# A change to a kernel

A Trainium2 kernel in raw Bass. Each change is traced through the code before it is run; then its result is given, and at the end why.

## The inputs

From the reference program:

~~~python
D_MODEL = 1024
BATCH = 1
SEQ = 512
DEPTH = 2
CHUNK = 64
D_MIX = D_MODEL
CONV_CH = D_MIX // 4
CONV_WIDTH = 31
HEAD_DIM = 64
N_Q_HEADS = (D_MIX // 2) // HEAD_DIM
N_KV_HEADS = 2
Q_PER_KV = N_Q_HEADS // N_KV_HEADS
ATTN_WIDTH = N_Q_HEADS * HEAD_DIM
KV_WIDTH = N_KV_HEADS * HEAD_DIM
WINDOW = 128
WINDOW_CHUNKS = WINDOW // CHUNK
ROPE_THETA = 500000.0
ROPE_DIM = HEAD_DIM // 4
GMLP_WIDTH = D_MIX // 4
GMLP_HEADS = 4
GMLP_HEAD_DIM = GMLP_WIDTH // GMLP_HEADS
GMLP_BLOCK = 128
OFF_CONV = 0
OFF_Q = OFF_CONV + 2 * CONV_CH
OFF_K = OFF_Q + ATTN_WIDTH
OFF_V = OFF_K + KV_WIDTH
OFF_GMLP = OFF_V + KV_WIDTH
D_IN = OFF_GMLP + 2 * GMLP_WIDTH
N_EXPERTS = 16
N_GROUPS = 4
EXPERTS_PER_GROUP = N_EXPERTS // N_GROUPS
TOP_K = 2
D_EXPERT = D_MODEL // 2
LN_EPS = 1e-5
DN_ALPHA = (2 * DEPTH) ** 0.25
DN_BETA = (8 * DEPTH) ** -0.25
kernel_name = 'hybrid_conv_swa_gmlp_moe_block'
_drawn_inputs = setup_inputs
def setup_inputs(seed: int = 0) -> dict:
    key = jax.random.key(seed)
    ks = jax.random.split(key, 24)
    f32 = jnp.float32
    def nrm(k, shape, scale):
        return jax.random.normal(k, shape, f32) * scale
    return {
        'x': nrm(ks[0], (BATCH, SEQ, D_MODEL), 1.0),
        'w_in': nrm(ks[1], (DEPTH, D_MODEL, D_IN), D_MODEL ** -0.5),
        'b_in': nrm(ks[2], (DEPTH, D_IN), 0.02),
        'conv_w': nrm(ks[3], (DEPTH, CONV_WIDTH, CONV_CH), CONV_WIDTH ** -0.5),
        'conv_b': nrm(ks[4], (DEPTH, CONV_CH), 0.02),
        'conv_ln_g': 1.0 + nrm(ks[5], (DEPTH, CONV_CH), 0.02),
        'conv_ln_b': nrm(ks[6], (DEPTH, CONV_CH), 0.02),
        'attn_sinks': nrm(ks[7], (DEPTH, N_Q_HEADS), 0.5),
        'gmlp_ln_g': 1.0 + nrm(ks[8], (DEPTH, GMLP_WIDTH), 0.02),
        'gmlp_ln_b': nrm(ks[9], (DEPTH, GMLP_WIDTH), 0.02),
        'gmlp_w_s': nrm(ks[10], (DEPTH, GMLP_HEADS, GMLP_BLOCK, GMLP_BLOCK), GMLP_BLOCK ** -0.5),
        'gmlp_b_s': 1.0 + nrm(ks[11], (DEPTH, GMLP_HEADS, GMLP_BLOCK), 0.02),
        'w_out': nrm(ks[12], (DEPTH, D_MIX, D_MODEL), (D_MIX ** -0.5) * DN_BETA),
        'b_out': nrm(ks[13], (DEPTH, D_MODEL), 0.02),
        'ln_mix_g': 1.0 + nrm(ks[14], (DEPTH, D_MODEL), 0.02),
        'ln_mix_b': nrm(ks[15], (DEPTH, D_MODEL), 0.02),
        'w_router': nrm(ks[16], (D_MODEL, N_EXPERTS), D_MODEL ** -0.5),
        'router_bias': nrm(ks[17], (N_EXPERTS,), 0.01),
        'exp_w_gate': nrm(ks[18], (DEPTH, N_EXPERTS, D_MODEL, D_EXPERT), D_MODEL ** -0.5),
        'exp_w_up': nrm(ks[19], (DEPTH, N_EXPERTS, D_MODEL, D_EXPERT), D_MODEL ** -0.5),
        'exp_w_down': nrm(ks[20], (DEPTH, N_EXPERTS, D_EXPERT, D_MODEL), (D_EXPERT ** -0.5) * DN_BETA),
        'ln_ffn_g': 1.0 + nrm(ks[21], (DEPTH, D_MODEL), 0.02),
        'ln_ffn_b': nrm(ks[22], (DEPTH, D_MODEL), 0.02),
    }
def setup_inputs(seed=0):
    import zlib
    import numpy as np
    out = dict(_drawn_inputs(seed))
    spreads = {}
    factors = {'conv_b': 3.059,
     'conv_ln_g': 4.06,
     'conv_ln_b': 5.261,
     'attn_sinks': 29.626,
     'gmlp_ln_g': 5.831,
     'gmlp_ln_b': 7.469,
     'gmlp_b_s': 5.387}
    for name, (base, spread) in spreads.items():
        noise = np.random.default_rng([zlib.crc32(name.encode()), seed]).standard_normal(out[name].shape)
        drawn = base * np.exp(spread * noise) if base else spread * noise
        out[name] = __import__('jax').numpy.asarray(drawn.astype(out[name].dtype))
    for name, factor in factors.items():
        out[name] = (out[name] * factor).astype(out[name].dtype)
    return out
~~~

## The kernel

This version passes the check below. Parts that the changes do not touch are left out, as marked.

~~~python
from contextlib import ExitStack
import numpy as np
import concourse.bass as bass
from concourse import mybir
F32 = mybir.dt.float32
BF16 = mybir.dt.bfloat16
I32 = mybir.dt.int32
F32R = mybir.dt.float32r
ALU = mybir.AluOpType
ACT = mybir.ActivationFunctionType
AX = mybir.AxisListType
P = 128
D = 1024
KD = D // P
T = 512
TT = T // P
DEPTH = 2
# ... lines 18 to 27 left out
E = 16
# ... lines 29 to 33 left out
ALPHA = (2 * DEPTH) ** 0.25
PIECE = 256
NPIECE = D_IN // PIECE
MAXCH = 48
# ... lines 38 to 40 left out
K_ID, K_IOTA, K_KE, K_KG, K_DEST = 0, 128, 256, 272, 276
NCONST = 284
# ... lines 43 to 47 left out
PIECES = NPIECE + 4
PIECE_FREE = {3: 3, 4: 4, 5: 6, 6: 8, 7: 10, 8: 12, 9: 14}
HALVES = 6
SLOTS = 3
POOL_HALF = 5
def build(nc, a):
    ctx = ExitStack()
    with ctx:
        def sem(name):
            return ctx.enter_context(nc.semaphore(name))
# ... lines 58 to 60 left out
        wh = [sb(f"wh{i}", [P, 2048], F32R) for i in range(SLOTS)]
        wl = [sb(f"wl{i}", [P, 2048], F32R) for i in range(SLOTS)]
        xTh = sb("xTh", [P, KD * T], F32R)
        xTl = sb("xTl", [P, KD * T], F32R)
        xtok = sb("xtok", [P, TT, D])
# ... lines 66 to 69 left out
        xg, ysb, sg = moemem[:, 0:1024], moemem[:, 1024:2048], moemem[:, 2048:2560]
# ... lines 71 to 73 left out
        rows3 = slot[0][0][:, 0:3072].rearrange("p (r n) -> p r n", r=3)
# ... lines 75 to 78 left out
        ycomb = [slot[0][1 + i // 2][:, 2048 * (i % 2):2048 * (i % 2) + 2048].rearrange("p (r n) -> p r n", r=2)
# ... lines 80 to 84 left out
        wraw = [slot[1][0][:, 2048 * i:2048 * i + 2048] for i in range(2)]
# ... lines 86 to 96 left out
        cst = sb("cst", [P, NCONST])
        col = sb("col", [P, NCOL])
        wr = sb("wr", [P, KD, E])
        ident = cst[:, K_ID:K_ID + P]
# ... lines 101 to 104 left out
        small = sb("small", [P, 160])
        startf = sb("startf", [P, DEPTH, E + 1])
        starti = sb("starti", [P, DEPTH * (E + 1)], I32)
        toki = sb("toki", [P, MAXCH], I32)
        dsti = sb("dsti", [P, MAXCH], I32)
        gatef = sb("gatef", [P, MAXCH])
# ... lines 111 to 114 left out
        eps = small[:, 0:1]
        mhalf = small[:, 1:5]
        bn6 = small[:, 8:20]
        mv = small[:, 20:28]
# ... lines 119 to 124 stand in the diff
        lg, ex, sel, smk, key, oh1, oh2, kk = (
            scr[:, 64 * i:64 * i + 64].rearrange("p (j e) -> p j e", j=TT) for i in range(8))
        pr = scr[:, 512:608].rearrange("p (g m) -> p g m", m=6)
# ... lines 128 to 135 left out
        tabf = scr[:, 752:752 + MAXCH]
        tab2 = scr[:, 800:800 + MAXCH]
        hotA = scr[:, 1024:2048].rearrange("p (q s) -> p q s", q=8)
        lgT = scr[0:E, 1024:1536]
        hotB = scr[:, 2048:2048 + 8 * 2 * MAXCH].rearrange("p (q v c) -> p q v c", q=8, v=2)
        wrp = [x[:, 0:KD * E].rearrange("p (k e) -> p k e", k=KD) for x in (wh[0], wl[0])]
        bank = [ctx.enter_context(nc.psum_tensor(f"bank{i}", [P, 512], F32)) for i in range(8)]
        x1d = [nc.dram_tensor(f"x1_rows{l}", [T, D], F32, kind="Internal").ap() for l in range(DEPTH)]
        yd = [nc.dram_tensor(f"y_rows{l}", [2 * T, D], F32, kind="Internal").ap() for l in range(DEPTH)]
        const_in, ones_set = sem("const_in"), sem("ones_set")
        col_in, mixc_in, row_in, gm_in = sem("col_in"), sem("mixc_in"), sem("row_in"), sem("gm_in")
        xT_in = [sem(f"xT_in{i}") for i in range(4)]
        xtok_in, wr_in = sem("xtok_in"), sem("wr_in")
        wraw_in = [sem(f"wraw_in{i}") for i in range(2)]
        rows_in = sem("rows_in")
        wexp_in = [[sem(f"{n}_in{r}") for n in ("gate", "up", "down")] for r in range(2)]
        dve_chain, pool_chain = sem("dve_chain"), sem("pool_chain")
        xT_high, xT_low = sem("xT_high"), sem("xT_low")
        piece_high, piece_low, last_low = sem("piece_high"), sem("piece_low"), sem("last_low")
        proj_done = sem("proj_done")
        proj_act, proj_dve = sem("proj_act"), sem("proj_dve")
        sig_set, glu_read, rot_done, rot_used = sem("sig_set"), sem("glu_read"), sem("rot_done"), sem("rot_used")
        odd_taps, odd_copied, conv_acc, mean_done, cen_set, sq_set, var_done, cvar_set, crs_set, diag_set, spread_done = (
            sem(n) for n in ("odd_taps", "odd_copied", "conv_acc", "mean_done", "cen_set", "sq_set", "var_done",
                             "cvar_set", "crs_set", "diag_set", "spread_done"))
        conv_norm, conv_raw, conv_high, conv_low = (
            sem(n) for n in ("conv_norm", "conv_raw", "conv_high", "conv_low"))
        v_turned, v_set, voff_in = sem("v_turned"), sem("v_set"), sem("voff_in")
        gv_turned, gvar_set, grstd_set, gvh_set, gvn_set, gm_done, gm_raw, gm_high, gm_low = (
            sem(n) for n in ("gv_turned", "gvar_set", "grstd_set", "gvh_set", "gvn_set", "gm_done",
                             "gm_raw", "gm_high", "gm_low"))
        ws_zeroed = sem("ws_zeroed")
        mask_set, s_done, s_max, p_done, pn_done, pt_done, pt_act, pt_dve, o_done, o_high, o_low = (
            sem(n) for n in ("mask_set", "s_done", "s_max", "p_done", "pn_done", "pt_done", "pt_act", "pt_dve",
                             "o_done", "o_high", "o_low"))
        xb_done, op_quarter, op_half, op_done = sem("xb_done"), sem("op_quarter"), sem("op_half"), sem("op_done")
        ln_var, ln_rstd, ln_norm, ln_scaled, ln_out = (
            sem(n) for n in ("ln_var", "ln_rstd", "ln_norm", "ln_scaled", "ln_out"))
        x1_stored, tr_done, tr_high, tr_low = sem("x1_stored"), sem("tr_done"), sem("tr_high"), sem("tr_low")
        wr_high, wr_low = sem("wr_high"), sem("wr_low")
        lgT_done, lgT_set = sem("lgT_done"), sem("lgT_set")
        lg_done, rt_sub, rt_exp, rt_sel, rk_done, rt_hot, tab_done, tab_set = (
            sem(n) for n in ("lg_done", "rt_sub", "rt_exp", "rt_sel", "rk_done", "rt_hot", "tab_done", "tab_set"))
        idx_set, gathered, dst_set = sem("idx_set"), sem("gathered"), sem("dst_set")
        gather_sent, scatter_sent = sem("gather_sent"), sem("scatter_sent")
        cur_set, scattered = sem("cur_set"), sem("scattered")
        xg_turned, xgT_high, xgT_low = sem("xg_turned"), sem("xgT_high"), sem("xgT_low")
        half_high, half_low, half_low_pool, half_used = (
            sem(n) for n in ("half_high", "half_low", "half_low_pool", "half_used"))
        split_done = [sem(f"{n}_split") for n in ("gate", "up", "down")]
        he_first = sem("he_first")
# ... lines 187 to 193 stand in the diff
            return eng.value_load(starti[0:1, bass.ds(l * (E + 1) + e, 1)], min_val=0, max_val=MAXCH - 1)
        def chunk_loops(eng, l, body):
            with eng.Fori(0, E // 2) as pair:
                starts = [first_chunk(eng, l, 2 * pair + r) for r in range(2)]
                for r in range(2):
                    if r == 1:
                        starts.append(first_chunk(eng, l, 2 * pair + 2))
# ... lines 201 to 207 stand in the diff
            return c * HALVES + (2 * (piece + 1) + SLOTS - HALVES * back)
        def lows_done(c, i):
            return c * (HALVES - 1) + (i + 1 if i < POOL_HALF else i)
        @block.sync
        def _(sp):
# ... lines 213 to 222 left out
            def load_piece(l, q):
                n = PIECES * l + q
# ... lines 225 to 229 left out
                dst = wraw[n % 2].rearrange("p (k n) -> p k n", n=src.shape[2])
                sp.dma_start(dst, src).then_inc(wraw_in[n % 2], 16)
            def load_expert(l, e, r, piece):
                w = a[("exp_w_gate", "exp_w_up", "exp_w_down")[piece]]
                k = KF if piece == 2 else KD
# ... lines 235 to 248 stand in the diff
                    sp.dma_start(xraw[:, 0:2, :], a["x_t"][0:256, :].rearrange("(k p) t -> p k t", p=P))\
                      .then_inc(xT_in[0], 16)
# ... lines 251 to 255 left out
                    sp.dma_start(cst[:, :], a["const"]).then_inc(const_in, 16)
                    mix_params(l)
                else:
                    sp.dma_start(col[:, :], a["cols"][l]).then_inc(col_in, 16)
# ... lines 260 to 271 stand in the diff
                sp.wait_ge(s_done, TT * (l + 1))
                sp.wait_ge(gm_done, 2 * (l + 1))
                sp.dma_start(rows3, a["rows_mix"][l].partition_broadcast(P)).then_inc(rows_in, 16)
# ... lines 275 to 282 left out
                sp.wait_ge(last_low, l + 1)
                sp.wait_ge(piece_low, (PIECES - 1) * (l + 1))
                load_expert(l, 1, 1, 0)
                sp.wait_ge(ln_out, TT * (2 * l + 1))
                load_expert(l, 0, 0, 0)
                sp.wait_ge(tab_set, l + 1)
                sp.wait_ge(xg_turned, first_chunk(sp, l, 0) * 2 + 2 * (l + 1))
                load_expert(l, 1, 1, 2)
                with sp.Fori(1, E // 2) as pair:
                    for r in range(2):
                        e = 2 * pair + r
                        done = first_chunk(sp, l, e - 1)
                        for piece in range(3):
                            sp.wait_ge(split_done[piece], done)
                            load_expert(l, e, r, piece)
                sp.wait_ge(split_done[0], first_chunk(sp, l, E - 1))
                sp.dma_start(rows3[:, 0:2, :], a["rows_ffn"][l].partition_broadcast(P)).then_inc(rows_in, 16)
                if l + 1 == DEPTH:
                    load_choices(l)
            for j in range(TT):
                sp.wait_ge(ln_out, TT * (2 * DEPTH - 1) + j + 1)
                sp.dma_start(a["out"][P * j:P * j + P, :], xtok[:, j, :]).then_inc(out_stored, 16)
            sp.wait_ge(out_stored, 16 * TT)
        @block.tensor
        def _(pe):
            def product(out, xs, ws, first, last):
                for n, (i, k) in enumerate(((0, 0), (1, 0), (0, 1))):
                    mm = pe.matmul(out, xs[i], ws[k], start=(first and n == 0), stop=(last and n == 2))
                return mm
            def project(l):
                task = [0]
                def channels(q, m, part=None):
                    t = task[0]
                    c = slice(0, T) if part is None else slice(T // 2 * part, T // 2 * part + T // 2)
                    if t >= 4 and t - 2 in PROJ_ACT:
                        pe.wait_ge(proj_act, l * len(PROJ_ACT) + PROJ_ACT.index(t - 2) + 1)
# ... lines 319 to 325 stand in the diff
                            pe.wait_ge(xT_low, k // 2 + 1)
                        mm = product(bank[t if t < 4 else t % 2][:, c], [w[i][:, k, P * m:P * m + P] for i in range(2)],
# ... lines 328 to 343 left out
                else:
# ... lines 345 to 347 left out
                    for part in range(2):
                        task[0] = 0
                        pe.wait_ge(tr_low, 2 * TT * q + 4 * (part + 1))
# ... lines 351 to 382 left out
            def turn_values(l):
                if l == 0:
                    pe.wait_ge(const_in, 16)
                pe.wait_ge(proj_act, l * len(PROJ_ACT) + PROJ_ACT.index(9) + 1)
# ... lines 387 to 390 left out
            def turn_gates(l):
                pe.wait_ge(proj_act, l * len(PROJ_ACT) + PROJ_ACT.index(11) + 1)
# ... lines 393 to 460 left out
            def spatial(l, m):
# ... lines 462 to 466 left out
                for j in range(TT):
                    for g in range(2):
                        h = 2 * m + g
                        mm = pe.matmul(bank[2][64 * g:64 * g + 64, P * j:P * j + P], gv[:, j, 64 * h:64 * h + 64],
# ... lines 471 to 477 stand in the diff
                    q = NPIECE + 2 * n + k // 4
                    if k % 4 == 0 and q < PIECES - 1:
                        pe.wait_ge(piece_low, (PIECES - 1) * l + q + 1)
                    elif k % 4 == 0:
                        pe.wait_ge(last_low, l + 1)
# ... lines 483 to 496 left out
            def out_second(l):
# ... lines 498 to 500 left out
                for j in range(TT):
                    out_rows(l, 1, j, 0, KD).then_inc(op_done, 1)
                    if j >= 2:
# ... lines 504 to 511 stand in the diff
                mm.then_inc(tr_done, 1)
            def logits(l):
                pe.wait_ge(tr_low, 2 * TT * (2 * l + 1))
# ... lines 515 to 520 left out
                for j in range(TT):
                    mm = pe.transpose(bank[1][:, E * j:E * j + E], lgT[:, P * j:P * j + P], ident[0:E, 0:E])
# ... lines 523 to 552 left out
            def widen(c, i):
                piece, _, s = halves(i)
# ... lines 555 to 566 left out
                mm.then_inc(half_used, 1)
            def narrow(l, c, i):
# ... lines 569 to 583 left out
                mm.then_inc(half_used, 1)
            def chunk(l, c):
# ... lines 586 to 594 left out
                turn_gathered(c + 1, l, 1)
                pe.wait_ge(he_set, c + 2)
                turn_hidden(1)
# ... lines 598 to 603 stand in the diff
                attend(l, 0)
                turn_probs(l, 1)
                scores(l, 3)
# ... lines 607 to 622 left out
                pe.wait_ge(tab_set, l + 1)
                pe.sem_inc(he_turned, 2)
                for i in range(2):
# ... lines 626 to 631 stand in the diff
                return col[:, C_BIN + i:C_BIN + i + 1]
            def tile(l, t):
                act.wait_ge(proj_done, PROJ * l + t + 1)
                return bank[t if t < 4 else t % 2][:, :]
            def piece(l, q):
                n = PIECES * l + q
                act.wait_ge(wraw_in[n % 2], 16 * (n // 2 + 1))
                if q in PIECE_FREE:
# ... lines 640 to 646 stand in the diff
                    for i in range(4):
                        act.wait_ge(xT_in[i], 16)
                        act.activation(xparts[0][:, 2 * i:2 * i + 2, :], xraw[:, 2 * i:2 * i + 2, :], ACT.Copy)\
                           .then_inc(xT_high, 1)
                    piece(l, 1)
                act.wait_ge(col_in, 16 * (l + 1))
                for m in range(2):
                    if l == 0 and m == 1:
                        piece(l, 2)
# ... lines 656 to 659 left out
                piece(l, 3)
                for m in range(4):
                    if m == 0:
                        piece(l, 4)
# ... lines 664 to 693 left out
            def odd_copy(l, m):
                act.wait_ge(odd_taps, 2 * l + m + 1)
                act.activation(cv[:, m, :], bank[7 - 4 * m][:, :], ACT.Copy).then_inc(odd_copied, 1)
# ... lines 697 to 705 left out
            def conv_split(l):
                act.wait_ge(proj_done, PROJ * (l + 1))
                for m in range(2):
                    act.wait_ge(conv_raw, 2 * l + m + 1)
                    act.activation(xparts[0][:, m, :], cv[:, m, :], ACT.Copy).then_inc(conv_high, 1)
            def gm_split(l, m):
                act.wait_ge(gm_raw, 2 * l + m + 1)
                act.activation(xparts[0][:, 6 + m, :], gmr[:, m, :], ACT.Copy).then_inc(gm_high, 1)
# ... lines 714 to 731 left out
            def heads_high(l, b):
                n = TT * l + b
                act.wait_ge(o_done, n + 1)
                act.activation(xparts[0][:, 2:6, P * b:P * b + P].rearrange("p m (c q) -> p m c q", c=2),
                               bank[3][:, :].rearrange("p (c m q) -> p m c q", c=2, m=4), ACT.Copy).then_inc(o_high, 1)
            def columns_high(q, j):
                act.wait_ge(tr_done, TT * q + j + 1)
                for i in range(2):
                    act.activation(xparts[0][:, 4 * i:4 * i + 4, P * j:P * j + P],
                                   turned(q, j, i)[:, :].rearrange("p (k t) -> p k t", k=4), ACT.Copy)\
                       .then_inc(tr_high, 1)
            def scaled(q, j):
                act.wait_ge(ln_rstd, TT * q + j + 1)
                act.wait_ge(ln_norm, TT * q + j + 1)
                act.activation(xtok[:, j, :], xtok[:, j, :], ACT.Copy, scale=rstd[:, j:j + 1]).then_inc(ln_scaled, 1)
# ... lines 747 to 751 left out
            def result(c, l, back):
                act.wait_ge(half_used, halves_done(c, 2, back))
                act.wait_ge(cur_set, c + (l + 2 - back))
                act.activation(ysb[:, 0:512], bank[5][:, :], ACT.Copy, scale=gate_cur[:, :])
                act.activation(ysb[:, 512:1024], bank[6][:, :], ACT.Copy, scale=gate_cur[:, :]).then_inc(y_set, 1)
            def half_high_part(c, i, l, pair, r):
# ... lines 758 to 760 left out
                act.wait_ge(half_used, c * HALVES + (i + 1))
                act.activation(wh[s][:, :], slot[r][p][:, cols], ACT.Copy).then_inc(half_high, 1)
            def gathered_high(c, l, i):
                act.wait_ge(xg_turned, c * 2 + (2 * l + 1 + i))
                act.activation(xgT[0][:, 4 * i:4 * i + 4, :], bank[2 + i][:, :].rearrange("p (k t) -> p k t", k=4),
                               ACT.Copy).then_inc(xgT_high, 1)
            def chunk(l, c, pair, r):
                act.wait_ge(half_used, halves_done(c, 1, 1))
# ... lines 769 to 778 left out
                act.wait_ge(half_used, halves_done(c, 0))
                act.wait_ge(he_turned, c * 2 + 2 * (l + 1))
                act.activation(sg, bank[0][:, :], ACT.Silu).then_inc(sg_set, 1)
                half_high_part(c, 5, l, pair, r)
            act.sem_inc(sg_set, 1)
            for l in range(DEPTH):
# ... lines 785 to 794 left out
                piece(l, PIECES - 1)
                scaled(2 * l, 0)
                scaled(2 * l, 1)
                columns_high(2 * l, 0)
                scaled(2 * l, 2)
                act.wait_ge(op_done, TT * (l + 1))
                act.wait_ge(wr_in, 16)
                act.activation(wrp[0], wr[:, :, :], ACT.Copy).then_inc(wr_high, 1)
                for j in range(1, TT):
                    columns_high(2 * l, j)
                act.activation(idle[:, :], eps, ACT.Exp)
                act.wait_ge(lgT_done, l + 1)
                act.activation(lgT, bank[0][0:E, :], ACT.Copy).then_inc(lgT_set, 1)
# ... lines 808 to 810 left out
                act.wait_ge(tab_set, l + 1)
                chunk_loops(act, l, lambda c, pair, r: chunk(l, c, pair, r))
# ... lines 813 to 825 stand in the diff
            def link(x):
                chain[0] += 1
                x.then_inc(dve_chain, 1)
                dve.wait_ge(dve_chain, chain[0])
            def norm_stats(src, j, halves):
                for i, s in enumerate(src):
                    link(dve.bn_stats(bn6[:, 6 * i:6 * i + 6], s))
                link(dve.bn_aggr(mv[:, 2 * j:2 * j + 2], bn6[:, 0:6 * halves]))
            def low(out, src, high):
                return dve.tensor_tensor(out, src, high.bitcast(F32), ALU.subtract)
            def rope(l, n, x):
                dve.wait_ge(rot_done, 5 * l + n + 1)
                dve.wait_ge(mixc_in, 16 * (l + 1))
                link(dve.tensor_tensor(tmp[:, 0:T], bank[4 + n % 2][:, :], sinT, ALU.mult))
                link(dve.tensor_tensor(x, x, cosT, ALU.mult))
                link(dve.tensor_tensor(x, x, tmp[:, 0:T], ALU.add))
# ... lines 842 to 866 left out
            def join_taps(l, m):
                dve.wait_ge(odd_copied, 2 * l + m + 1)
                dve.tensor_tensor(cv[:, m, :], bank[6 - 4 * m][:, :], cv[:, m, :], ALU.add).then_inc(conv_acc, 1)
# ... lines 870 to 881 left out
            def softmax_norm(l, b):
# ... lines 883 to 887 left out
                dve.tensor_tensor(Pm[i], Pm[i], ssum[i].unsqueeze(2).broadcast_to([P, NQ, P]), ALU.mult).then_inc(pn_done, 1)
# ... lines 889 to 894 left out
            def gmlp(l, m):
# ... lines 896 to 898 left out
                link(dve.tensor_tensor(gmr[:, m, :].rearrange("p (j i) -> p j i", j=TT), ps, bc, ALU.add))
                dve.tensor_tensor(gmr[:, m, :], gmr[:, m, :], u[:, m, :], ALU.mult).then_inc(gm_raw, 1)
            def conv_lows(l):
                for m in range(2):
                    dve.wait_ge(conv_high, 2 * l + m + 1)
                    low(xparts[1][:, m, :], cv[:, m, :], xparts[0][:, m, :]).then_inc(conv_low, 1)
            def gm_lows(l, m):
                dve.wait_ge(gm_high, 2 * l + m + 1)
                low(xparts[1][:, 6 + m, :], gmr[:, m, :], xparts[0][:, 6 + m, :]).then_inc(gm_low, 1)
            def heads_low(l, b):
                dve.wait_ge(o_high, TT * l + b + 1)
                h, w = (x[:, 2:6, P * b:P * b + P].rearrange("p m (c q) -> p m c q", c=2) for x in xparts)
                low(w, bank[3][:, :].rearrange("p (c m q) -> p m c q", c=2, m=4), h).then_inc(o_low, 1)
            def columns_low(q, j):
                for i in range(2):
                    dve.wait_ge(tr_high, 2 * (TT * q + j) + i + 1)
                    h, w = (x[:, 4 * i:4 * i + 4, P * j:P * j + P] for x in xparts)
                    low(w, turned(q, j, i)[:, :].rearrange("p (k t) -> p k t", k=4), h).then_inc(tr_low, 1)
# ... lines 917 to 934 stand in the diff
                    link(dve.bn_aggr(mv[:, 2 * j:2 * j + 2], bnm[j]))
                link(dve.tensor_scalar(ve[:, j:j + 1], mv[:, 2 * j + 1:2 * j + 2], EPS, None, ALU.add))
                dve.sem_inc(ln_var, 1)
            def add_mix(l, j, n):
                x = xtok[:, j, 512 * n:512 * n + 512]
                link(dve.tensor_tensor(x, x, bank[4 * n + j][:, :], ALU.add))
                link(dve.bn_stats(bnm[j][:, 6 * n:6 * n + 6], x))
            def norm_out(l, j, ffn):
                q = TT * (2 * l + ffn) + j
                dve.wait_ge(ln_rstd, q + 1)
                dve.wait_ge(ln_norm, q + 1)
# ... lines 946 to 963 stand in the diff
                dve.wait_ge(lg_done, l + 1)
                ps = bank[1][:, 0:TT * E].rearrange("p (j e) -> p j e", j=TT)
                top, tot, s1, s2, m1, m2 = r4
                link(dve.tensor_reduce(top, ps, AX.X, ALU.max))
                link(dve.tensor_tensor(lg, ps, bc3(top, E), ALU.subtract))
                dve.sem_inc(rt_sub, 1)
                dve.wait_ge(rt_exp, l + 1)
                link(dve.tensor_reduce(tot, ex, AX.X, ALU.add))
                link(dve.reciprocal(tot, tot))
                link(dve.tensor_tensor(ex, ex, bc3(tot, E), ALU.mult))
                rb = col[:, C_RB:C_RB + E].unsqueeze(1).broadcast_to([P, TT, E])
                link(dve.tensor_tensor(sel, ex, rb, ALU.add))
                s4 = sel.rearrange("p j (g m) -> p (j g) m", g=G)
                dve.tensor_tensor(pr[:, :, 0:3], s4[:, :, 0:3], s4[:, :, 1:4], ALU.add)
                dve.tensor_tensor(pr[:, :, 3:5], s4[:, :, 0:2], s4[:, :, 2:4], ALU.add)
                link(dve.tensor_tensor(pr[:, :, 5:6], s4[:, :, 0:1], s4[:, :, 3:4], ALU.add))
                link(dve.tensor_reduce(gsc.rearrange("p j g -> p (j g)"), pr, AX.X, ALU.max))
                def first_max(hot, vals, keys, width, m):
                    link(dve.tensor_reduce(m, vals, AX.X, ALU.max))
                    link(dve.tensor_tensor(hot, vals, bc3(m, width), ALU.is_equal))
# ... lines 984 to 1030 left out
                iota = cst[:, K_IOTA:K_IOTA + P]
# ... lines 1032 to 1046 left out
            def hidden(c):
                dve.wait_ge(half_used, halves_done(c, 1))
                dve.wait_ge(sg_set, c + 2)
                dve.tensor_tensor(sg[:, 0:256], bank[1][:, 0:256], sg[:, 0:256], ALU.mult).then_inc(he_first, 1)
                dve.tensor_tensor(sg[:, 256:512], bank[1][:, 256:512], sg[:, 256:512], ALU.mult).then_inc(he_set, 1)
# ... lines 1052 to 1055 left out
            def half_low_part(c, i, r):
                p, cols, s = halves(i)
                dve.wait_ge(half_high, c * HALVES + (i + 1))
                low(wl[s][:, :], slot[r][p][:, cols], wh[s][:, :]).then_inc(half_low, 1)
                if i in (1, 3):
                    dve.wait_ge(half_low, lows_done(c, i))
                    dve.sem_inc(split_done[p], 1)
# ... lines 1063 to 1080 left out
            dve.wait_ge(piece_high, 1)
            low(wl[0][:, :], wraw[0], wh[0][:, :]).then_inc(piece_low, 1)
# ... lines 1083 to 1086 left out
            for l in range(DEPTH):
# ... lines 1088 to 1114 left out
                for m in range(2):
                    dve.tensor_tensor(cv[:, m, :], cv[:, m, :], bank[7][:, :], ALU.subtract).then_inc(cen_set, 1)
# ... lines 1117 to 1120 left out
                dve.tensor_scalar(cve, bank[7][:, 0:TT], EPS, None, ALU.add).then_inc(cvar_set, 1)
# ... lines 1122 to 1138 left out
                for m in range(2):
                    dve.tensor_tensor(cv[:, m, :], cv[:, m, :], bank[7][:, :], ALU.mult).then_inc(conv_norm, 1)
# ... lines 1141 to 1153 left out
                gmlp(l, 1)
                gm_lows(l, 1)
                copy_turned(l, 3)
# ... lines 1157 to 1168 stand in the diff
                    columns_low(2 * l, j)
                route(l)
                chunk_loops(dve, l, lambda c, pair, r: chunk(l, c, pair, r))
# ... lines 1172 to 1183 stand in the diff
            def link(x):
                chain[0] += 1
                x.then_inc(pool_chain, 1)
                pool.wait_ge(pool_chain, chain[0])
# ... lines 1188 to 1210 stand in the diff
                    pool.wait_ge(piece_low, (PIECES - 1) * (l + 1) + 2)
                    piece_lows(l + 1, 2)
            def store(to, q, j):
                pool.wait_ge(ln_out, TT * q + j + 1)
                return pool.dma_start(to[P * j:P * j + P, :], xtok[:, j, :])
            def gather(c, l):
                pool.tensor_copy(gather_idx[:, :], toki[:, bass.ds(c, 1)]).then_inc(idx_set, 1)
                pool.wait_ge(idx_set, c + (l + 1))
                pool.sem_inc(gather_sent, 1)
                pool.indirect_dma_start(xg, None, x1d[l], bass.IndirectOffsetOnAxis(ap=gather_idx[:, :], axis=0),
                                        bounds_check=T - 1, oob_is_err=False).then_inc(gathered, 16)
            def scatter(c, l, back):
                pool.wait_ge(dst_set, c + (l + 2 - back))
                pool.wait_ge(y_set, c + (l + 2 - back))
                pool.sem_inc(scatter_sent, 1)
                pool.indirect_dma_start(yd[l], bass.IndirectOffsetOnAxis(ap=scatter_idx[:, :], axis=0), ysb, None,
                                        bounds_check=2 * T - 1, oob_is_err=False).then_inc(scattered, 16)
            def chunk(l, c, r):
# ... lines 1229 to 1231 left out
                scatter(c, l, 1)
                p, cols, s = halves(POOL_HALF)
                pool.wait_ge(half_high, c * HALVES + (POOL_HALF + 1))
                pool.tensor_tensor(wl[s][:, :], slot[r][p][:, cols], wh[s][:, :].bitcast(F32), ALU.subtract)\
                    .then_inc(half_low_pool, 1)
# ... lines 1237 to 1243 stand in the diff
            for l in range(DEPTH):
                if l == 0:
                    pool.wait_ge(piece_low, 1)
# ... lines 1247 to 1257 left out
                for j in range(TT):
                    link(pool.tensor_scalar(xtok[:, j, :], xtok[:, j, :], ALPHA, None, ALU.mult))
# ... lines 1260 to 1265 left out
                for i, op in ((0, ALU.mult), (1, ALU.add)):
# ... lines 1267 to 1270 left out
                pool.wait_ge(rows_in, 32 * l + 16)
                for j in range(TT):
# ... lines 1273 to 1284 stand in the diff
    m = np.zeros((P, NMIX), np.float32)
    p = np.arange(P)
    half = ROPE // 2
    c[:, K_ID:K_ID + P] = np.eye(P)
    c[:, K_IOTA:K_IOTA + P] = p[None, :]
# ... lines 1290 to 1346 left out
~~~

## The check

Each version is built for the chip and then run in the instruction-level simulator with its race detector on. The run must end, and the outputs must be finite and agree with the reference within bounds. A version can fail by a data race, a semaphore race, a deadlock, NaN or inf, wrong values, a read of memory that it has not written, or a refusal by the build. The simulator fills memory that was never written with NaN and refuses most reads of bytes that still belong to an earlier tile.

## Change 1, to the kernel above

~~~diff
--- before.py
+++ after.py
@@ -119,6 +119,8 @@
         ve = small[:, 28:32]
         rstd = small[:, 32:36]
         cve, crs = small[:, 36:40], small[:, 40:44]
+        last_tok = small[:, 44:45]
+        last_hot = sg
         bnm = [small[:, 112 + 12 * j:124 + 12 * j] for j in range(TT)]
         smax, snmax, ses, ssum = ([small[:, 48 + 32 * b + 8 * i:56 + 32 * b + 8 * i] for b in range(2)]
                                   for i in range(4))
@@ -187,7 +189,8 @@
         sg_set, he_set, he_turned, heT_high, heT_low, y_set = (
             sem(n) for n in ("sg_set", "he_set", "he_turned", "heT_high", "heT_low", "y_set"))
         y_in = [sem(f"y_in{i}") for i in range(TT)]
-        y_joined = [sem(f"y_joined{i}") for i in range(1, TT)]
+        y_joined = [sem(f"y_joined{i}") for i in range(2, TT)]
+        y_zeroed, xc_set, last_set, y_added = sem("y_zeroed"), sem("xc_set"), sem("last_set"), sem("y_added")
         out_stored = sem("out_stored")
         block = ctx.enter_context(nc.Block())
         def first_chunk(eng, l, e):
@@ -201,7 +204,9 @@
                     with eng.Fori(starts[r], starts[r + 1]) as c:
                         body(c, pair, r)
         def turned(q, j, i):
-            return bank[4 + 2 * (j % 2) + i] if q % 2 else bank[4 * i + j]
+            return bank[2 * j + i] if q % 2 else bank[4 * i + j]
+        def shifted(l, ffn):
+            return (0, 2) if ffn and l + 1 < DEPTH else (0, 1, 2)
         def halves(i):
             return i // 2, slice(2048 * (i % 2), 2048 * (i % 2) + 2048), i % SLOTS
         def halves_done(c, piece, back=0):
@@ -235,14 +240,19 @@
                 sp.dma_start(slot[r][piece][:, :].rearrange("p (k n) -> p k n", k=k), w[bass.ds(l * E + e, 1), :, :]
                              .rearrange("o (k p) n -> p (o k) n", p=P)).then_inc(wexp_in[r][piece], 16)
             def load_choices(l):
-                end = first_chunk(sp, l, E)
-                sp.wait_ge(split_done[1], end)
-                sp.wait_ge(split_done[2], end)
-                sp.wait_ge(scattered, (end + (l + 1)) * 16)
+                last, end = first_chunk(sp, l, E - 1), first_chunk(sp, l, E)
+                sp.wait_ge(scattered, end * 16)
+                sp.wait_ge(split_done[1], last)
+                sp.wait_ge(split_done[2], last)
                 y = yd[l].rearrange("(r j p) n -> j p r n", r=2, p=P)
                 for j in range(TT):
-                    n = 1 if j else 2
+                    n = 1 if j >= 2 else 2
                     sp.dma_start(ycomb[j][:, 0:n, :], y[j][:, 0:n, :]).then_inc(y_in[j], 16)
+            def zero_choices():
+                sp.wait_ge(pool_chain, 1)
+                for l in range(DEPTH):
+                    for r in range(8):
+                        sp.dma_start(yd[l][P * r:P * r + P, :], xg).then_inc(y_zeroed, 16)
             for l in range(DEPTH):
                 if l == 0:
                     load_piece(l, 0)
@@ -260,12 +270,14 @@
                     sp.wait_ge(split_done[0], first_chunk(sp, l - 1, E))
                     load_piece(l, 0)
                     load_piece(l, 1)
+                    load_choices(l - 1)
                     sp.wait_ge(split_done[2], first_chunk(sp, l - 1, E))
                     mix_params(l)
-                    load_choices(l - 1)
                 for q in range(2, PIECES):
                     sp.wait_ge(piece_low, (PIECES - 1) * l + q - 1)
                     load_piece(l, q)
+                    if q == 9 and l == 0:
+                        zero_choices()
                     if q == 4 and l == 0:
                         sp.dma_start(wr[:, :, :], a["w_router"].rearrange("(k p) e -> p k e", p=P)).then_inc(wr_in, 16)
                         sp.dma_start(xtok[:, :, :], a["x"].rearrange("(j p) n -> p j n", p=P)).then_inc(xtok_in, 16)
@@ -319,7 +331,7 @@
                     elif t >= 4:
                         pe.wait_ge(proj_dve, l * len(PROJ_DVE) + PROJ_DVE.index(t - 2) + 1)
                     pe.wait_ge(piece_low, (PIECES - 1) * l + q + 1)
-                    n = (PIECES * l + q) % SLOTS
+                    n = ((PIECES + 1) * l + q) % SLOTS
                     w = [x[:, :].rearrange("p (k n) -> p k n", k=KD) for x in (wh[n], wl[n])]
                     for k in range(KD):
                         if l == 0 and t == 0 and k % 2 == 0:
@@ -471,7 +483,7 @@
                                        wsT[:, h, :], start=True, stop=True)
                 mm.then_inc(gm_done, 1)
             def out_weights(l, q):
-                s = (PIECES * l + q) % SLOTS
+                s = ((PIECES + 1) * l + q) % SLOTS
                 return [x[:, :].rearrange("p (k n) -> p k n", k=4) for x in (wh[s], wl[s])]
             def out_rows(l, n, j, lo, hi):
                 for k in range(lo, hi):
@@ -504,8 +516,6 @@
                         turn(2 * l, j - 2)
             def turn(q, j):
                 pe.wait_ge(ln_out, TT * q + j + 1)
-                if q % 2 and j >= 2:
-                    pe.wait_ge(tr_low, 2 * (TT * q + j - 1))
                 for k in range(KD):
                     mm = pe.transpose(turned(q, j, k // 4)[:, P * (k % 4):P * (k % 4) + P],
                                       xtok[:, j, P * k:P * k + P], ident)
@@ -598,6 +608,16 @@
                 pe.wait_ge(y_set, c + (l + 1))
                 narrow(l, c, 4)
                 narrow(l, c, 5)
+            def add_choices(l, j, end):
+                pe.wait_ge(xc_set, TT * l + j + 1)
+                for h in range(2):
+                    pe.matmul(bank[2 * j + h][:, :], ident, xtok[:, j, 512 * h:512 * h + 512], start=True, stop=False)
+                pe.wait_ge(last_set, l + 1)
+                pe.wait_ge(y_set, end + (l + 1))
+                for h in range(2):
+                    mm = pe.matmul(bank[2 * j + h][:, :], last_hot[:, P * j:P * j + P], ysb[:, 512 * h:512 * h + 512],
+                                   start=False, stop=True)
+                mm.then_inc(y_added, 1)
             pe.sem_inc(half_used, SLOTS)
             for l in range(DEPTH):
                 project(l)
@@ -626,6 +646,9 @@
                     turn_gathered(first_chunk(pe, l, 0), l, i)
                 with pe.Fori(first_chunk(pe, l, 0), first_chunk(pe, l, E)) as c:
                     chunk(l, c)
+                end = first_chunk(pe, l, E)
+                for j in range(TT):
+                    add_choices(l, j, end)
         @block.scalar
         def _(act):
             def bias(i):
@@ -640,7 +663,7 @@
                     act.wait_ge(proj_done, PROJ * l + PIECE_FREE[q])
                 elif q == PIECES - 1:
                     act.wait_ge(op_quarter, l + 1)
-                act.activation(wh[n % SLOTS][:, :], wraw[n % 2], ACT.Copy).then_inc(piece_high, 1)
+                act.activation(wh[(n + l) % SLOTS][:, :], wraw[n % 2], ACT.Copy).then_inc(piece_high, 1)
             def project(l):
                 if l == 0:
                     piece(l, 0)
@@ -813,13 +836,23 @@
                 end = first_chunk(act, l, E)
                 for i in range(2):
                     hidden_high(end, l, i)
+                if l + 1 < DEPTH:
+                    act.wait_ge(half_used, halves_done(end, 1, 1))
+                    piece(l + 1, 0)
+                    act.wait_ge(half_used, halves_done(end, 1, 1) + 1)
+                    piece(l + 1, 1)
                 result(end, l, 1)
                 if l + 1 < DEPTH:
-                    for n in range(2):
-                        piece(l + 1, n)
-                    for j in range(TT):
-                        columns_high(2 * l + 1, j)
+                    scaled(2 * l + 1, 0)
+                    columns_high(2 * l + 1, 0)
+                    columns_high(2 * l + 1, 1)
+                    scaled(2 * l + 1, 2)
+                    columns_high(2 * l + 1, 2)
+                    columns_high(2 * l + 1, 3)
                     piece(l + 1, 2)
+                else:
+                    for j in range(TT - 1):
+                        scaled(2 * l + 1, j)
         @block.vector
         def _(dve):
             chain = [0]
@@ -917,18 +950,12 @@
             def piece_lows(l, q):
                 n = PIECES * l + q
                 dve.wait_ge(piece_high, n + 1)
-                low(wl[n % SLOTS][:, :], wraw[n % 2], wh[n % SLOTS][:, :]).then_inc(piece_low, 1)
+                low(wl[(n + l) % SLOTS][:, :], wraw[n % 2], wh[(n + l) % SLOTS][:, :]).then_inc(piece_low, 1)
             def norm_in(l, j, ffn):
                 q = 2 * l + ffn
                 if ffn:
-                    dve.wait_ge(y_in[j], 16 * (l + 1))
-                    if j:
-                        dve.wait_ge(y_joined[j - 1], 16 * (l + 1))
-                    link(dve.scalar_tensor_tensor(xtok[:, j, :], xtok[:, j, :], ALPHA, ycomb[j][:, 0, :],
-                                                  ALU.mult, ALU.add))
-                    if j == 0:
-                        link(dve.tensor_tensor(xtok[:, j, :], xtok[:, j, :], ycomb[0][:, 1, :], ALU.add))
-                    norm_stats([xtok[:, j, 0:512], xtok[:, j, 512:1024]], j, 2)
+                    dve.wait_ge(y_added, TT * l + j + 1)
+                    norm_stats([bank[2 * j][:, :], bank[2 * j + 1][:, :]], j, 2)
                 else:
                     dve.wait_ge(op_done, TT * l + j + 1)
                     add_mix(l, j, 1)
@@ -946,18 +973,42 @@
                 dve.wait_ge(ln_out, q)
                 dve.scalar_tensor_tensor(xtok[:, j, :], xtok[:, j, :], rstd[:, j:j + 1], rows3[:, 1 if ffn else 2, :],
                                          ALU.mult, ALU.add).then_inc(ln_out, 1)
-            def norm(l, ffn):
-                dve.wait_ge(rows_in, 32 * l + (32 if ffn else 16))
-                for j in range(TT):
-                    norm_in(l, j, ffn)
+            def join(l, j):
+                dve.wait_ge(y_in[j], 16 * (l + 1))
+                if j >= 2:
+                    dve.wait_ge(y_joined[j - 2], 16 * (l + 1))
+                x = dve.scalar_tensor_tensor(xtok[:, j, :], xtok[:, j, :], ALPHA, ycomb[j][:, 0, :], ALU.mult, ALU.add)
+                if j < 2:
+                    link(x)
+                    x = dve.tensor_tensor(xtok[:, j, :], xtok[:, j, :], ycomb[j][:, 1, :], ALU.add)
+                x.then_inc(xc_set, 1)
+            def hot_last(l):
+                at = dve.value_load(starti[0:1, bass.ds(l * (E + 1) + E, 1)], min_val=1, max_val=MAXCH - 1)
+                link(dve.tensor_copy(last_tok, toki[:, bass.ds(at - 1, 1)]))
+                iota = cst[:, K_IOTA:K_IOTA + P]
+                for j in range(TT):
+                    x = dve.tensor_scalar(last_hot[:, P * j:P * j + P], iota, float(P * j), last_tok,
+                                          ALU.add, ALU.is_equal)
+                x.then_inc(last_set, 1)
+            def norm_mix(l):
+                dve.wait_ge(rows_in, 32 * l + 16)
+                for j in range(TT):
+                    norm_in(l, j, 0)
                     dve.scalar_tensor_tensor(xtok[:, j, :], xtok[:, j, :], mv[:, 2 * j:2 * j + 1],
-                                             rows3[:, 0 if ffn else 1, :], ALU.subtract, ALU.mult).then_inc(ln_norm, 1)
-                    if ffn or j == TT - 1:
-                        norm_out(l, j, ffn)
-                    if ffn and l + 1 < DEPTH and j >= 1:
-                        columns_low(2 * l + 1, j - 1)
-                    if not ffn and j >= 2:
+                                             rows3[:, 1, :], ALU.subtract, ALU.mult).then_inc(ln_norm, 1)
+                    if j == TT - 1:
+                        norm_out(l, j, 0)
+                    if j >= 2:
                         columns_low(2 * l, j - 2)
+            def norm_ffn(l, j):
+                norm_in(l, j, 1)
+                for h in range(2):
+                    c = slice(512 * h, 512 * h + 512)
+                    x = dve.scalar_tensor_tensor(xtok[:, j, c], bank[2 * j + h][:, :], mv[:, 2 * j:2 * j + 1],
+                                                 rows3[:, 0, c], ALU.subtract, ALU.mult)
+                x.then_inc(ln_norm, 1)
+                if j not in shifted(l, 1):
+                    norm_out(l, j, 1)
             def bc3(x, n):
                 return x.unsqueeze(2).broadcast_to([P, x.shape[1], n])
             def route(l):
@@ -1157,12 +1208,12 @@
                 heads_low(l, 3)
                 dve.wait_ge(piece_high, PIECES * (l + 1))
                 n = PIECES * (l + 1) - 1
-                low(wl[n % SLOTS][:, :], wraw[n % 2], wh[n % SLOTS][:, :]).then_inc(last_low, 1)
+                low(wl[(n + l) % SLOTS][:, :], wraw[n % 2], wh[(n + l) % SLOTS][:, :]).then_inc(last_low, 1)
                 for j in range(TT):
                     dve.wait_ge(xb_done, TT * l + j + 1)
                     dve.wait_ge(op_half, TT * l + j + 1)
                     add_mix(l, j, 0)
-                norm(l, 0)
+                norm_mix(l)
                 dve.wait_ge(wr_high, l + 1)
                 low(wrp[1], wr[:, :, :], wrp[0]).then_inc(wr_low, 1)
                 for j in range(2, TT):
@@ -1172,12 +1223,25 @@
                 end = first_chunk(dve, l, E)
                 for i in range(2):
                     hidden_low(end, l, i)
+                hot_last(l)
+                join(l, 0)
                 if l + 1 < DEPTH:
                     for q in range(2):
                         piece_lows(l + 1, q)
-                norm(l, 1)
+                dve.wait_ge(rows_in, 32 * l + 32)
+                join(l, 1)
+                join(l, 2)
+                norm_ffn(l, 0)
+                join(l, 3)
+                norm_ffn(l, 1)
                 if l + 1 < DEPTH:
-                    columns_low(2 * l + 1, TT - 1)
+                    columns_low(2 * l + 1, 0)
+                    columns_low(2 * l + 1, 1)
+                norm_ffn(l, 2)
+                norm_ffn(l, 3)
+                if l + 1 < DEPTH:
+                    columns_low(2 * l + 1, 2)
+                    columns_low(2 * l + 1, 3)
         @block.gpsimd
         def _(pool):
             chain = [0]
@@ -1188,23 +1252,36 @@
             def piece_lows(l, q):
                 n = PIECES * l + q
                 pool.wait_ge(piece_high, n + 1)
-                pool.tensor_tensor(wl[n % SLOTS][:, :], wraw[n % 2], wh[n % SLOTS][:, :].bitcast(F32), ALU.subtract)\
+                pool.tensor_tensor(wl[(n + l) % SLOTS][:, :], wraw[n % 2], wh[(n + l) % SLOTS][:, :].bitcast(F32), ALU.subtract)\
                     .then_inc(piece_low, 1)
             def join_choices(l):
                 y = yd[l].rearrange("(r j p) n -> j p r n", r=2, p=P)
-                for j in range(1, TT):
+                for j in range(2, TT):
                     pool.wait_ge(y_in[j], 16 * (l + 1))
-                    pool.dma_start(ycomb[j][:, 0, :], y[j][:, 1, :], accum_op=ALU.add).then_inc(y_joined[j - 1], 16)
+                    pool.dma_start(ycomb[j][:, 0, :], y[j][:, 1, :], accum_op=ALU.add).then_inc(y_joined[j - 2], 16)
             def norm(l, ffn):
                 q = 2 * l + ffn
                 if ffn:
                     join_choices(l)
-                for j in range(TT):
+                before = l * (len(shifted(0, 0)) + len(shifted(0, 1))) + (len(shifted(l, 0)) if ffn else 0)
+                def spread_of(j):
                     pool.wait_ge(ln_var, TT * q + j + 1)
                     pool.tensor_tensor(rstd[:, j:j + 1], ve[:, j:j + 1], mhalf[:, 0:1], ALU.pow).then_inc(ln_rstd, 1)
-                    if not ffn and j < TT - 1:
-                        pool.wait_ge(ln_scaled, (TT - 1) * l + j + 1)
-                        pool.tensor_tensor(xtok[:, j, :], xtok[:, j, :], rows3[:, 2, :], ALU.add).then_inc(ln_out, 1)
+                def shift(j):
+                    if j in shifted(l, ffn):
+                        pool.wait_ge(ln_scaled, before + shifted(l, ffn).index(j) + 1)
+                        if ffn and j > 0:
+                            pool.wait_ge(ln_out, TT * q + j)
+                        pool.tensor_tensor(xtok[:, j, :], xtok[:, j, :], rows3[:, 1 if ffn else 2, :], ALU.add)\
+                            .then_inc(ln_out, 1)
+                if ffn:
+                    spread_of(0)
+                for j in range(TT):
+                    if not ffn:
+                        spread_of(j)
+                    elif j + 1 < TT:
+                        spread_of(j + 1)
+                    shift(j)
                     if not ffn:
                         store(x1d[l], q, j).then_inc(x1_stored, 16)
                 if ffn and l + 1 < DEPTH:
@@ -1237,7 +1314,7 @@
                 pool.wait_ge(half_low_pool, c + 1)
                 pool.wait_ge(half_low, lows_done(c, HALVES - 1))
                 pool.sem_inc(split_done[p], 1)
-                pool.wait_ge(scattered, (c + (l + 1)) * 16)
+                pool.wait_ge(scattered, (c + 1) * 16)
                 pool.tensor_copy(gate_cur[:, :], gatef[:, bass.ds(c, 1)]).then_inc(cur_set, 1)
                 pool.tensor_copy(scatter_idx[:, :], dsti[:, bass.ds(c, 1)]).then_inc(dst_set, 1)
             link(pool.memset(xg, 0.0))
@@ -1273,12 +1350,13 @@
                     pool.tensor_tensor(xtok[:, j, :], xtok[:, j, :], rows3[:, 0, :], ALU.add).then_inc(xb_done, 1)
                 norm(l, 0)
                 pool.wait_ge(x1_stored, 16 * TT * (l + 1))
+                if l == 0:
+                    pool.wait_ge(y_zeroed, 16 * 8 * DEPTH)
                 pool.wait_ge(tab_set, l + 1)
                 pool.memset(gate_cur[:, :], 1.0).then_inc(cur_set, 1)
                 pool.memset(scatter_idx[:, :], OOB).then_inc(dst_set, 1)
                 gather(first_chunk(pool, l, 0), l)
                 chunk_loops(pool, l, lambda c, pair, r: chunk(l, c, r))
-                scatter(first_chunk(pool, l, E), l, 1)
                 norm(l, 1)
 def constants():
     c = np.zeros((P, NCONST), np.float32)
~~~

### Trace

1. Hunks in order.
 - Names: `last_tok` is small[:, 44:45]; `last_hot` is `sg`.
 - Semaphores: `y_joined` shrinks to j=2,3; `y_zeroed`, `xc_set`, `last_set`, `y_added` are new.
 - `turned` for odd q uses bank[2*j+i]; `shifted` is new.
 - SP: `load_choices` waits less and moves before `mix_params`; `zero_choices` is new.
 - PE: slot index becomes (12*l+q)%3; the turn wait is removed; `add_choices` fills banks 0 to 7.
 - ACT: slot (n+l)%3, earlier pieces, `scaled` for the ffn norm.
 - DVE: `join`, `hot_last`, `norm_mix`, `norm_ffn`, new tail order.
 - Pool: `spread_of`/`shift`, scattered count c+1, `y_zeroed` wait, last scatter removed.

2. Columns of `small`. mv ends at 28, ve 32, rstd 36, cve/crs 44, smax starts at 48. Column 44 is unused in the printed lines.

3. Scatter counts. Chunk numbers run across layers, as `cur_set, c + (l + 2 - back)` implies. Each chunk sends one scatter of the previous result, the first of a layer being the OOB one. After chunk c the total is c+1 in either layer, since the extra scatter per layer is gone. `scattered, (c + 1) * 16` and `scattered, end * 16` agree. `y_set` after the final `result` is end+l+1, which PE waits for. `dst_set` and `cur_set` still gain one memset per layer. `scatter_sent` has no printed waiter; left-out lines cannot be judged.

4. May `result(end)` overwrite ysb while a scatter reads it? It waits `cur_set` at end+l+1, which follows chunk end-1's wait for scattered end*16. The only later reader is PE, whose `y_added` leads to Pool's memset of gate_cur in the next layer.

5. Rows never scattered. The last chunk's rows of `yd` would be unwritten, hence `zero_choices`: 2*8 DMAs of 128 rows, 16 each, 256 in all; Pool waits 16*8*2 = 256 before the first gather. `pool_chain` 1 is `link(pool.memset(xg, 0.0))`, the first link. Scatters, then SP's reads, follow Pool's wait. Whether moemem is shared with mixer data before q==9 is in left-out lines; the printed lines show no other writer of `xg` before the gather.

6. Does the hot product add the right rows? last_hot[lane, t] is 1 where t+128j equals the lane's token; lhsT.T @ ysb gives token rows. `at - 1` is the last chunk, which is right. The int column is converted by tensor_copy into `last_tok` and linked before use as a pointer scalar. A padding lane whose token is out of range matches nothing; how the tables pad is left out. Operands are fp32 in SBUF and the output is one whole bank. The first matmul has start=True, the second start=False, so by the Trainium skill's PSUM page on accumulation flags the second adds; no other start falls on that bank between them.

7. Who still uses `sg` when `hot_last` writes it? `hidden_low(end, l, i)` precedes it; its body is left out, but ACT's `he_turned` ordering and the `heT_high` name place it after PE's transposes. The last Silu is before that.

8. Banks under `add_choices`. j=0 writes banks 0 and 1 before the y_set wait. Their readers, Silu and `hidden`, finished before `he_set`, which PE waited for in `chunk`. Banks 4 to 6 are written at j=2,3, after j=0's `y_set` wait in PE order, so `result(end)` has read 5 and 6. Banks 2 and 3 hold the prefetched turn of chunk end, which no ACT chunk reads. DVE reads 2j, 2j+1 only after `y_added` j+1, while PE is on later banks.

9. Turns. turn(1, j) writes 2j, 2j+1 after `ln_out`, and DVE's last read of these came before `ln_norm`. Projection part 0 writes banks 0 to 3 after tr_low 8+4, which is columns_low of j=0 and 1, exactly the readers of banks 0 to 3. j=2,3 live in banks 4 to 7, so the removed turn wait guarded a reuse that is gone.

10. Weight slots. PIECES is 7+4 = 11. Layer 1 piece 0: n=11, (11+1)%3 = 0; PE (12+0)%3 = 0; DVE and Pool the same. The last piece, n=21, gives slot 1 everywhere. halves_done(end,1,1) = 6end+4+3-6 = 6end+1: with the seed of 3, four halves of the last chunk are used, so half 3, slot 0's last, is free. +1 frees half 4, slot 1. Piece 2 takes slot 2 after `result` waited 6end+3.

11. SP's weaker waits. ycomb lies in slot[0][1] and slot[0][2], expert 14's last; split_done ≥ first_chunk(15) covers them, expert 15 being r=1. With 1024 choices over 16 experts an empty expert 14 is not expected. Could the scattered wait block load_piece? Both pieces are issued before it. mix_params still waits for split_done[2] at end.

12. Deadlock walk, layer 0 tail. DVE: hot_last, join(0) (y_in[0] depends only on chunk work), piece_lows for pieces 0 and 1, whose ACT halves need half 4 used; PE needs heT lows, already issued. Then join 1, 2, norm_ffn(0) needs y_added 1: `result`, xc_set 1, last_set, all earlier. join(3) waits for Pool's accumulate; Pool runs join_choices first. norm_ffn(1) raises ln_var; Pool does spread 1, then shift 0 on ACT's scaled 0; norm_out(1) waits ln_out 4q+1, supplied. add_choices(3) needs only join(3). PE turns 0 and 1, ACT columns 0 and 1, DVE lows 0 and 1, norm_ffn(2): ln_var and ln_norm. ACT scaled 2 proceeds. Pool's spread(3) precedes shift(2), and DVE reaches norm_in(3) without needing shift(2), as 2 is in `shifted`. norm_out(3) waits for shift 2. The chain completes.

13. Last layer. shifted is (0,1,2), ACT scales 0,1,2. Pool: spread 1, shift 0, spread 2, shift 1, spread 3, shift 2; DVE norm_out(3). `before` is 5+3 = 8, and ln_scaled was 3+2+3 = 8. `ln_out` rises in j order, so output stores are safe.

14. Same-engine reads on DVE. `mv` is linked; join's second add follows `link(x)` for j<2; norm_out waits `ln_norm`. In `norm_ffn` the two halves write disjoint columns, and the increment on the later one follows in VectorE's strict FIFO. Pool's read of rows3[:,1] follows `ln_scaled`, which follows DVE's rows_in wait. The next rows3 load waits for layer 1's s_done, which follows all `ln_out`.

15. Weighing. No fault is found in the printed lines. The riskiest access is `add_choices` writing all eight banks; `pe.wait_ge(y_set, end + (l + 1))` at j=0 closes banks 5 and 6, and `xc_set` orders xtok. What remains is the left-out placement of moemem and unseen waits in the chunk bodies. The forecast is a pass.

Verdict before the run: it passes the check (chance of passing: 77 in 100).

### Result

The version passed the check. It also gave the right result on a Trainium2 chip.

## Why change 1 passed

A near version failed with a data race:

~~~text
RaceCondition: Single-core race (core 0)
WRITE(wh2) without proper synchronization with prior op READ(wh2) which is Pool instruction #145, but this WRITE is only synchronized with Pool instructions through #142.
Prior Instruction I-5664 :  PL TensorTensor wait:S[half_high]>=R[Pool_tmp_5661] out=[dt.float32r@wl2_set:[[2048, 128], [1, 2048]]] in=[dt.float32@w_down1_set+2048:[[4096, 128], [1, 2048]], dt.float32@wh2_set:[[2048, 128], [1, 2048]]] op=AluOpType.subtract  update:S[half_low_pool]++1
[cut]
~~~

From that version to this one (the hunks that bear on the fault; one other is left out):

~~~diff
--- before.py
+++ after.py
@@ -332,5 +332,5 @@
                         pe.wait_ge(proj_dve, l * len(PROJ_DVE) + PROJ_DVE.index(t - 2) + 1)
                     pe.wait_ge(piece_low, (PIECES - 1) * l + q + 1)
-                    n = (PIECES * l + q) % SLOTS
+                    n = ((PIECES + 1) * l + q) % SLOTS
                     w = [x[:, :].rearrange("p (k n) -> p k n", k=KD) for x in (wh[n], wl[n])]
                     for k in range(KD):
@@ -484,5 +484,5 @@
                 mm.then_inc(gm_done, 1)
             def out_weights(l, q):
-                s = (PIECES * l + q) % SLOTS
+                s = ((PIECES + 1) * l + q) % SLOTS
                 return [x[:, :].rearrange("p (k n) -> p k n", k=4) for x in (wh[s], wl[s])]
             def out_rows(l, n, j, lo, hi):
@@ -664,5 +664,5 @@
                 elif q == PIECES - 1:
                     act.wait_ge(op_quarter, l + 1)
-                act.activation(wh[n % SLOTS][:, :], wraw[n % 2], ACT.Copy).then_inc(piece_high, 1)
+                act.activation(wh[(n + l) % SLOTS][:, :], wraw[n % 2], ACT.Copy).then_inc(piece_high, 1)
             def project(l):
                 if l == 0:
@@ -951,5 +951,5 @@
                 n = PIECES * l + q
                 dve.wait_ge(piece_high, n + 1)
-                low(wl[n % SLOTS][:, :], wraw[n % 2], wh[n % SLOTS][:, :]).then_inc(piece_low, 1)
+                low(wl[(n + l) % SLOTS][:, :], wraw[n % 2], wh[(n + l) % SLOTS][:, :]).then_inc(piece_low, 1)
             def norm_in(l, j, ffn):
                 q = 2 * l + ffn
@@ -1209,5 +1209,5 @@
                 dve.wait_ge(piece_high, PIECES * (l + 1))
                 n = PIECES * (l + 1) - 1
-                low(wl[n % SLOTS][:, :], wraw[n % 2], wh[n % SLOTS][:, :]).then_inc(last_low, 1)
+                low(wl[(n + l) % SLOTS][:, :], wraw[n % 2], wh[(n + l) % SLOTS][:, :]).then_inc(last_low, 1)
                 for j in range(TT):
                     dve.wait_ge(xb_done, TT * l + j + 1)
@@ -1253,5 +1253,5 @@
                 n = PIECES * l + q
                 pool.wait_ge(piece_high, n + 1)
-                pool.tensor_tensor(wl[n % SLOTS][:, :], wraw[n % 2], wh[n % SLOTS][:, :].bitcast(F32), ALU.subtract)\
+                pool.tensor_tensor(wl[(n + l) % SLOTS][:, :], wraw[n % 2], wh[(n + l) % SLOTS][:, :].bitcast(F32), ALU.subtract)\
                     .then_inc(piece_low, 1)
             def join_choices(l):
~~~

The tightest place is the start of layer 1's first weight piece, which now runs before the last chunk has released every split-weight slot. `halves_done(end, 1, 1)` is 6·end + 1. `half_used` is seeded with `SLOTS` = 3, so that value means 6·end − 2 halves used, that is halves 0 to 3 of the last chunk. Half 3 sits in slot 0. With `wh[(n + l) % SLOTS]` and n = 11, piece 0 goes to slot 0. Piece 1 goes to slot 1 after one more use, which frees half 4. Piece 2 goes to slot 2 only after `result` has waited for 6·end + 3, when all six halves are used.

The near version wrote `wh[n % SLOTS]`: 11 % 3 = 2. Slot 2 holds half 5, whose low part is Pool's subtraction on `POOL_HALF`. The message names that subtraction as the prior reader of `wh2`, writing `wl2` from `w_down1+2048`. The unnamed later write is likely ACT's piece 0, since its wait covers only half 3.

The deciding rule comes from the code: a slot may be refilled only after a wait that covers its last readers. PE, DVE and Pool use the same shifted index, so all engines agree on the slot. The moved `load_choices` still waits on the same three semaphores, with lower counts, and does not touch `wh2`.

The trace in hindsight. The forecast was right. Step 10 decided it: it recounted 6·end + 1, matched half 3 to slot 0 and half 4 to slot 1, and found the same index on PE, ACT, DVE and Pool. Step 5 left the sharing of `moemem` open, step 6 the table padding, and steps 7 and 8 took the `he_turned` ordering and the readers of banks 2 and 3 from left-out bodies. Step 11's view that an empty expert 14 "is not expected" is a guess about the data. The pass settles these for the inputs run; an empty expert 14 was not shown to be run.

To carry over. When a producer of a rotating buffer is moved ahead of the previous phase's end, compute which slot its index gives and which slot its wait count has released, including the seed of the counter, and check that every engine uses the same index.
